# A change to a kernel

A Trainium2 kernel in raw Bass. Each change is traced through the code before it is run; then its result is given, and at the end why.

## The inputs

From the reference program:

~~~python
D_MODEL = 1024
BATCH = 1
SEQ = 256
DEPTH = 2
HEAD_DIM = 64
ROPE_THETA = 10000.0
NORM_EPS = 1e-6
Q_BLOCK = 128
D_FF = 2816
A_HEADS = 4
IDX_HEADS = 4
IDX_DIM = 64
DSA_TOPK_MAX = 256
B_HEADS = 4
MOBA_BLOCK = 256
MOBA_TOPK = 3
C_HEADS = 8
C_GROUPS = 2
C_REP = C_HEADS // C_GROUPS
CMP_BLOCK = 32
CMP_STRIDE = 16
CMP_HIDDEN = 128
SLC_BLOCK = 64
SLC_TOPN = 16
WINDOW = 512
FORCE_SCORE = 1e30
N_BRANCH = 3
A_WIDTH = A_HEADS * HEAD_DIM
B_WIDTH = B_HEADS * HEAD_DIM
C_WIDTH = C_HEADS * HEAD_DIM
IN_SIZES = (A_WIDTH, 2 * HEAD_DIM, IDX_HEADS * IDX_DIM, IDX_DIM, IDX_HEADS, 3 * B_WIDTH, C_WIDTH, 6 * C_GROUPS * HEAD_DIM, 3 * C_HEADS, N_BRANCH * D_MODEL)
IN_COLS = sum(IN_SIZES)
kernel_name = 'hybrid_dsa_moba_nsa_macaron'
_drawn_inputs = setup_inputs
def setup_inputs(seed: int = 0) -> dict:
    key = jax.random.key(seed)
    k = jax.random.split(key, 22)
    L, D = DEPTH, D_MODEL
    def nrm(kk, shape, fan_in):
        return jax.random.normal(kk, shape, jnp.float32) * (fan_in ** -0.5)
    def gain(kk, shape):
        return 1.0 + 0.05 * jax.random.normal(kk, shape, jnp.float32)
    cmp_in = CMP_BLOCK * HEAD_DIM
    return {
        'x': jax.random.normal(k[0], (BATCH, SEQ, D), jnp.float32),
        'ffn1_norm': gain(k[1], (L, D)),
        'ffn1_w_gate': nrm(k[2], (L, D, D_FF), D),
        'ffn1_w_up': nrm(k[3], (L, D, D_FF), D),
        'ffn1_w_down': nrm(k[4], (L, D_FF, D), D_FF),
        'mix_norm': gain(k[5], (L, D)),
        'w_in': nrm(k[6], (L, D, IN_COLS), D),
        'cmp_pos_k': 0.1 * jax.random.normal(k[7], (L, CMP_BLOCK, HEAD_DIM), jnp.float32),
        'cmp_w1_k': nrm(k[8], (L, cmp_in, CMP_HIDDEN), cmp_in),
        'cmp_w2_k': nrm(k[9], (L, CMP_HIDDEN, HEAD_DIM), CMP_HIDDEN),
        'cmp_pos_v': 0.1 * jax.random.normal(k[10], (L, CMP_BLOCK, HEAD_DIM), jnp.float32),
        'cmp_w1_v': nrm(k[11], (L, cmp_in, CMP_HIDDEN), cmp_in),
        'cmp_w2_v': nrm(k[12], (L, CMP_HIDDEN, HEAD_DIM), CMP_HIDDEN),
        'w_branch_a': nrm(k[13], (L, A_WIDTH, D), A_WIDTH),
        'w_branch_b': nrm(k[14], (L, B_WIDTH, D), B_WIDTH),
        'w_branch_c': nrm(k[15], (L, C_WIDTH, D), C_WIDTH),
        'w_out': nrm(k[16], (L, D, D), D),
        'ffn2_norm': gain(k[17], (L, D)),
        'ffn2_w_gate': nrm(k[18], (L, D, D_FF), D),
        'ffn2_w_up': nrm(k[19], (L, D, D_FF), D),
        'ffn2_w_down': nrm(k[20], (L, D_FF, D), D_FF),
        'final_norm': gain(k[21], (D,)),
    }
def setup_inputs(seed=0):
    import zlib
    import numpy as np
    out = dict(_drawn_inputs(seed))
    spreads = {}
    factors = {'cmp_pos_k': 8.0}
    for name, (base, spread) in spreads.items():
        noise = np.random.default_rng([zlib.crc32(name.encode()), seed]).standard_normal(out[name].shape)
        drawn = base * np.exp(spread * noise) if base else spread * noise
        out[name] = jnp.asarray(drawn.astype(out[name].dtype))
    for name, factor in factors.items():
        out[name] = (out[name] * factor).astype(out[name].dtype)
    return out
~~~

## The kernel

This version passes the check below. Parts that the changes do not touch are left out, as marked.

~~~python
from contextlib import ExitStack
import numpy as np
import concourse.bass as bass
from concourse import mybir
F32 = mybir.dt.float32
F32R = mybir.dt.float32r
BF16 = mybir.dt.bfloat16
ALU = mybir.AluOpType
ACT = mybir.ActivationFunctionType
AX_X = mybir.AxisListType.X
ds = bass.ds
P = 128
SEQ, D, DFF, DEPTH = 256, 1024, 2816, 2
NT = SEQ // P
KD = D // P
HD = 64
EPS = 1e-6
ATT_SCALE = HD ** -0.5
IDX_SCALE = (4 * HD) ** -0.5
TOPK = SEQ // 4
NCMP, CMP_STRIDE, CMP_BLOCK = 15, 16, 32
CPAD = 16
# ... lines 23 to 30 left out
SLAB = 2048
FSTEP = 256
NSTEP = DFF // FSTEP
FFN_SLABS = 3 * NSTEP
MIX_SLABS = 33
LAYER_SLABS = 2 * FFN_SLABS + MIX_SLABS
# ... lines 37 to 40 left out
NQB, NKB, NRB = 10, 8, 18
# ... lines 42 to 57 left out
ENDS = ["B", "W0", "W1", "A"]
SLOTS = [0, 1, 2, 3, 4, 5, 6, None, 7, None]
def pair_at(e):
    return SLOTS[e] if 0 <= e < len(SLOTS) else None
# ... lines 62 to 67 stand in the diff
          w_branch_a, w_branch_b, w_branch_c, w_out, ffn2_w_gate, ffn2_w_up, ffn2_w_down, final_norm,
          rows_dram, cos_t, sin_t, out):
    ctx = ExitStack()
    with ctx:
        def sb(name, shape, dt=F32):
            return ctx.enter_context(nc.sbuf_tensor(name, shape, dt))
        def sem(name):
            return ctx.enter_context(nc.semaphore(name))
        raw = sb("raw", [P, 3, SLAB])
# ... lines 77 to 79 left out
        ht_hi = sb("ht_hi", [P, KD, SEQ], F32R)
        ht_lo = sb("ht_lo", [P, KD, SEQ], F32R)
        at_hi = sb("at_hi", [P, 2, SEQ], F32R)
        at_lo = sb("at_lo", [P, 2, SEQ], F32R)
        scr = sb("scr", [P, 4 * SEQ])
# ... lines 85 to 88 left out
        gr = sb("gates", [P, NT * 3 * D])
# ... lines 90 to 99 left out
        w1 = [[v.rearrange("p (j c) -> p j c", j=8) for v in halves] for halves in
              ((w1_k[:, :], gr[:, 512:1536]),
               (prob_all[:, 1024:2048], p_t[:, 0:2, :].rearrange("p f c -> p (f c)")))]
        pc_t = w1_k[:, 0:SEQ]
        qn_t = prob[:, 1, 512:1536].rearrange("p (b c) -> p b c", b=4)
        bt_hi = sb("bt_hi", [P, 2, SEQ], F32R)
        bt_lo = sb("bt_lo", [P, 2, SEQ], F32R)
# ... lines 107 to 112 stand in the diff
        ident_b = sb("ident_b", [P, P], BF16)
        fold = sb("fold", [P, 64])
        cmask = sb("cmask", [P, NT, SEQ])
        cmask_b = sb("cmask_b", [P, NT, SEQ], BF16)
# ... lines 117 to 123 left out
        msq = sb("msq", [P, NT])
        mhalf = sb("mhalf", [P, NT])
        rstd = sb("rstd", [P, NT])
# ... lines 127 to 141 left out
        ps = ctx.enter_context(nc.psum_tensor("ps", [P, 8, 512], F32))
# ... lines 143 to 152 left out
        raw_in = [sem(f"raw_in{n}") for n in range(3)]
        hi_done = sem("hi_done")
        lo_done = sem("lo_done")
        slab_used = sem("slab_used")
        waited = sem("waited")
        x_in_sb = [sem(f"x_in{n}") for n in range(3)]
        zeros_in = sem("zeros_in")
        first_in = [sem(f"first_in{n}") for n in range(len(FIRST) - 3)]
        first_hi = sem("first_hi")
        first_lo = sem("first_lo")
        warmed = sem("warmed")
        rows_in = sem("rows_in")
        tables_in = sem("tables_in")
        setup_pe = sem("setup_pe")
        setup_v = sem("setup_v")
        setup_g = sem("setup_g")
        setup_w = sem("setup_w")
        w1_in = [sem(f"w1_in{v}") for v in range(2)]
        compressed_ps = sem("compressed_ps")
        x_new = sem("x_new")
        xt_ps = sem("xt_ps")
        hth = sem("hth")
        htl = sem("htl")
        ssq_done = sem("ssq_done")
        rstd_ready = sem("rstd_ready")
        sub_out = sem("sub_out")
# ... lines 179 to 198 left out
        o_ps = sem("o_ps")
        heads_hi = sem("heads_hi")
        ot_ps = sem("ot_ps")
        ot_h = sem("ot_h")
# ... lines 203 to 208 stand in the diff
        def first_bank(f):
            return 6 if f else 4
        def of(s):
            return s if isinstance(s, tuple) else (0, s)
        def slot(s):
            return of(s)[1] % 3
        def wait_raw(eng, l, s):
            i, c = of(s)
            eng.wait_ge(raw_in[c % 3], l * (32 * LAYER_SLABS // 3) + i * 32 + 32 * (c // 3 + 1))
        def wait_used(eng, l, s):
            i, c = of(s)
            eng.wait_ge(slab_used, l * LAYER_SLABS + i * 3 + (c + 1 + 3))
        def wait_hi(eng, l, s):
            i, c = of(s)
            eng.wait_ge(hi_done, l * LAYER_SLABS + i * 3 + c + 1)
        def wait_lo(eng, l, s):
            i, c = of(s)
            eng.wait_ge(lo_done, l * LAYER_SLABS + i * 3 + c + 1 + 3)
        def piece_cols(p):
            return slice(p[1] * 512, (p[1] + p[2]) * 512)
        def apart(eng):
            eng.sem_inc(waited, 1)
# ... lines 231 to 257 left out
        HID_T, K_OUT, V_OUT = slice(256, 320), slice(320, 352), slice(352, 416)
# ... lines 259 to 274 left out
        def copy_fill(copy, f):
            bank = 4 + f % 4
            if f >= len(FILLS):
                v = f - len(FILLS)
                src = ps[:, bank, :].rearrange("p (g c) -> p g c", g=2)
# ... lines 280 to 289 left out
            if k0 == k1:
                copy(q_t[:, b0:b0 + 2, :].rearrange("p b c -> p (b c)"), ps[:, bank, :], ATT_SCALE if k0 == "qs" else 1.0)
                return
            for j, (kind, b) in enumerate(FILLS[f][1:]):
                src = ps[:, bank, j * SEQ:(j + 1) * SEQ]
                if kind == "k":
                    copy(k_t[:, b, :], src, 1.0)
                else:
                    copy(q_t[:, b, :], src, ATT_SCALE if kind == "qs" else 1.0)
        def load_x(eng, n):
# ... lines 300 to 311 stand in the diff
            count = [0]
            def step(ins, name=None):
                count[0] += 1
                ins.then_inc(v_step, 1)
# ... lines 316 to 327 left out
            def convert_piece(p):
                s, c = p[0], piece_cols(p)
                if p[:2] in PIECE:
                    dve.wait_ge(first_in[PIECE[p[:2]]], 32)
                    dve.wait_ge(first_hi, PIECE[p[:2]] + 1)
                else:
                    wait_raw(dve, 0, s)
                    wait_hi(dve, 0, s)
                nc.vector.tensor_tensor(wlo[:, s, c], raw[:, s, c], whi[:, s, c].bitcast(F32), ALU.subtract)\
# ... lines 337 to 344 stand in the diff
                                                   ALU.subtract).then_inc(htl, 1)
            def residual(l, n, bank0, factor, last_slab, banks=None):
                for g in range(4):
                    if g == 2 and banks:
                        convert(l, last_slab + 2)
                        prep(l, n + 1, banks, [0])
                    half, t = g // 2, g % 2
                    if g < 3:
                        dve.wait_ge(sub_out, (l * 3 + n) * 3 + g + 1)
                    else:
                        wait_used(dve, l, last_slab)
                    xv = x[:, t, half * 512:(half + 1) * 512]
                    nc.vector.scalar_tensor_tensor(xv, ps[:, bank0 + g, :], factor, xv, ALU.mult,
                                                   ALU.add).then_inc(x_new, 1)
                if banks:
                    prep(l, n + 1, banks, [1])
            def products(l, f, i):
                r = l * 2 + f
                for t in range(NT):
# ... lines 364 to 367 left out
                    nc.vector.scalar_tensor_tensor(act[:, t, :], ps[:, bank, FSTEP:2 * FSTEP], rstd[:, t:t + 1],
                                                   sg[:, t, :], ALU.mult, ALU.mult).then_inc(act_done, 1)
            def act_rest(l, f, i):
                dve.wait_ge(ath, (l * 2 + f) * NSTEP + i + 1)
                hi, lo = act_parts(i)
                nc.vector.tensor_tensor(lo, ps[:, 2, :], hi.bitcast(F32), ALU.subtract).then_inc(atl, 1)
            def ffn(l, f):
                n, s0 = 2 * f, f * (FFN_SLABS + MIX_SLABS)
# ... lines 376 to 384 left out
                dve.wait_ge(rstd_ready, (l * 3 + n) * 3 + 3)
# ... lines 386 to 388 left out
                def one(i, end=False):
                    r, c = (0, 3 * i) if isinstance(i, int) else (i, 0)
                    convert(l, (r, s0 + c + 1))
                    convert(l, (r, s0 + c + 2))
# ... lines 393 to 395 left out
                    if not end:
                        convert(l, (r, s0 + c + 3))
                    if not isinstance(i, int):
                        act_rest(l, f, i)
# ... lines 400 to 406 stand in the diff
                dve.wait_ge(proj_done, l * 12 + 2 * u + 2)
                for c0, nh, b0, dup in ROPE[u]:
                    src = pr[:, :, c0:c0 + nh * HD].rearrange("p t (h c) -> p t h c", h=nh)
# ... lines 410 to 463 left out
            def compressed_out(l):
                dve.wait_ge(cmp_ps, l * 3 + 3)
                src = ps[:, 7, K_OUT].rearrange("p (g c) -> p g c", g=2)
# ... lines 467 to 540 left out
            def branch_out(l, br, order, pieces=range(4)):
                for g in pieces:
                    half, t = g // 2, g % 2
                    if g < 3:
                        dve.wait_ge(y_ps, l * 9 + order * 3 + g + 1)
                    else:
                        wait_used(dve, l, FFN_SLABS + (M_BR, M_BR + 2, M_BR + 3)[order])
                    dve.wait_ge(gate_ready, l * 12 + 4 * br + 2 * half + t + 1)
# ... lines 549 to 562 left out
            def mixer(l):
# ... lines 564 to 591 left out
                done = 0
# ... lines 593 to 629 left out
                branch_out(l, 0, 2, range(3, 4))
                convert(l, S + 30)
                for n in range(2, 4):
                    turned_rest(l, n)
# ... lines 634 to 641 stand in the diff
                count[0] = 0
                ffn(l, 0)
                mixer(l)
                ffn(l, 1)
# ... lines 646 to 655 stand in the diff
            def step(ins):
                n[0] += 1
                ins.then_inc(setup_g, 1)
            def own():
                pool.wait_ge(setup_g, n[0])
            step(nc.gpsimd.memset(mhalf[:, :], -0.5))
# ... lines 662 to 690 left out
            for part in x_in_sb:
                pool.wait_ge(part, 16)
            pool.sem_inc(x_new, 4)
            def norm(p):
                pool.wait_ge(ssq_done, p * NT + NT)
                apart(pool)
                nc.gpsimd.tensor_scalar(msq[:, :], ssq[:, :], 1.0 / D, EPS, ALU.mult, ALU.add).then_inc(rstd_ready, 1)
                pool.wait_ge(rstd_ready, p * 3 + 1)
                nc.gpsimd.tensor_tensor(rstd[:, :], msq[:, :], mhalf[:, :], ALU.pow).then_inc(rstd_ready, 1)
                pool.wait_ge(rstd_ready, p * 3 + 2)
                apart(pool)
                nc.gpsimd.tensor_scalar(hrstd[:, :], rstd[:, :], 0.5, None, ALU.mult).then_inc(rstd_ready, 1)
            for l in range(DEPTH):
                norm(l * 3)
                norm(l * 3 + 1)
                for w in range(6):
                    for t in range(NT):
                        pool.wait_ge(gate_t, l * 12 + 2 * w + t + 1)
                        apart(pool)
                        gv = gate[:, t, w // 2, (w % 2) * 512:(w % 2 + 1) * 512]
                        nc.gpsimd.tensor_scalar(gv, gv, 0.5, 0.5, ALU.mult, ALU.add).then_inc(gate_ready, 1)
                for g in range(4):
                    half, t = g // 2, g % 2
                    wait_step(pool, l, ("gated", 2, g))
# ... lines 715 to 737 stand in the diff
                wait_used(eng, l, (i, c - 3))
                n = slot(s)
                nc.scalar.activation(whi[:, n, 0:w], raw[:, n, 0:w], ACT.Copy).then_inc(hi_done, 1)
            def convert_piece(p):
                s, c = p[0], piece_cols(p)
                if p[:2] in PIECE:
                    eng.wait_ge(first_in[PIECE[p[:2]]], 32)
                else:
                    wait_raw(eng, 0, s)
                nc.scalar.activation(whi[:, s, c], raw[:, s, c], ACT.Copy)\
                    .then_inc(first_hi if p[:2] in PIECE else hi_done, 1)
            def squares(p):
                for t in range(NT):
                    nc.scalar.activation(p_t[:, t, :].bitcast(BF16), x[:, t, :], ACT.Square,
                                         accum_out=ssq[:, t:t + 1]).then_inc(ssq_done, 1)
            def prep(l, n, banks, blocks=range(4)):
                for k in [2 * b + j for b in blocks for j in range(2)]:
                    eng.wait_ge(xt_ps, (l * 3 + n) * 4 + k // 2 + 1)
                    src = ps[:, banks[(k // 2) % 2], (k % 2) * SEQ:(k % 2 + 1) * SEQ]
                    nc.scalar.activation(ht_hi[:, k, :], src, ACT.Copy,
                                         scale=gain(l, n, k)).then_inc(hth, 1)
                if 3 in blocks and not l == n == 0:
                    squares(l * 3 + n)
            def silu(l, f, i, first):
                r, s0 = l * 2 + f, f * (FFN_SLABS + MIX_SLABS)
                wait_used(eng, l, s0 + 1 if first else s0 + 3 * i if isinstance(i, int) else (i, s0))
                for t in range(NT):
                    if not first:
                        eng.wait_ge(act_done, r * (2 * NSTEP) + i * 2 + t - 1)
                    nc.scalar.activation(sg[:, t, :], ps[:, t + (first_bank(f) if first else 0), 0:FSTEP], ACT.Silu,
                                         scale=rstd[:, t:t + 1]).then_inc(silu_done, 1)
            def act_round(l, f, i):
                eng.wait_ge(at_ps, (l * 2 + f) * NSTEP + i + 1)
                nc.scalar.activation(act_parts(i)[0], ps[:, 2, :], ACT.Copy).then_inc(ath, 1)
            def ffn(l, f):
                n, s0 = 2 * f, f * (FFN_SLABS + MIX_SLABS)
# ... lines 774 to 787 left out
                eng.wait_ge(rstd_ready, (l * 3 + n) * 3 + 3)
# ... lines 789 to 804 left out
            def project_out(l, u):
                w = 512 if u < 5 else LASTU
                wait_used(eng, l, FFN_SLABS + (2 * u + 1 if u < 5 else 12))
                for t in range(NT):
                    nc.scalar.activation(pr[:, t, u * 512:u * 512 + w], ps[:, 2 * (u % 2) + t, 0:w], ACT.Copy,
                                         scale=rstd[:, t:t + 1]).then_inc(proj_done, 1)
            def gates(l, w):
                wait_used(eng, l, FFN_SLABS + 14 + 2 * w)
                for t in range(NT):
                    nc.scalar.activation(gate[:, t, w // 2, (w % 2) * 512:(w % 2 + 1) * 512], ps[:, t, :], ACT.Tanh,
                                         scale=hrstd[:, t:t + 1]).then_inc(gate_t, 1)
            def exps(l, e, before=None):
                pair, b = PAIRS[e], e % 2
                if pair == "I":
                    eng.wait_ge(sc_ps, l * len(PAIRS) + e + 1)
                    for t in range(NT):
                        o = prob_view(b, t).rearrange("p (j e) c -> p j e c", e=2)
                        ins = nc.scalar.activation(o, score_views(t), ACT.Relu, scale=IDX_SCALE)
                    ins.then_inc(exp_done, 1)
# ... lines 824 to 831 left out
                for t in range(NT):
# ... lines 833 to 836 left out
                    for h in range(4):
                        ins = nc.scalar.activation(prob_view(b, t)[:, h, :], score_head(t, h), ACT.Exp,
                                                   bias=nmax[:, b, 4 * t + h:4 * t + h + 1],
                                                   accum_out=den[:, b, 4 * t + h:4 * t + h + 1])
                    ins.then_inc(exp_half, 1)
            def prob_out(l, e, f):
                eng.wait_ge(pt_ps, l * PT_LAYER + fills_before(e) + f + 1)
                if PAIRS[e] == "C":
                    nc.scalar.activation(pc_t, ps[:, pt_bank(e, f), 0:SEQ], ACT.Copy).then_inc(pt_a, 1)
# ... lines 846 to 848 left out
                nc.scalar.activation(p_t[:, f, :], ps[:, pt_bank(e, f), :], ACT.Copy).then_inc(pt_a, 1)
            def heads_out(l, n):
                eng.wait_ge(o_ps, l * 6 + products_to(PAIRS.index(ENDS[n])))
                if n >= 2:
                    wait_used(eng, l, FFN_SLABS + 24)
                hi = heads_parts(n)[0]
                nc.scalar.activation(hi[:, :, :].rearrange("p j c -> p (j c)"), ps[:, heads_bank(n), :],
                                     ACT.Copy).then_inc(heads_hi, 1)
            def turned(l, n):
                k, bank = 2 * n, 4 + n
                eng.wait_ge(ot_ps, l * 4 + n + 1)
                nc.scalar.activation(ht_hi[:, k:k + 2, :].rearrange("p k c -> p (k c)"), ps[:, bank, :],
                                     ACT.Copy).then_inc(ot_h, 1)
            def mixer(l):
# ... lines 863 to 865 left out
                for m in range(2, 14):
                    convert(l, S + m, last_width.get(S + m, SLAB))
                    if m == 3:
                        eng.wait_ge(rstd_ready, (l * 3 + 1) * 3 + 3)
# ... lines 870 to 872 left out
                for f in range(0, NFILL, 2):
                    if f == T1 + 1:
                        convert(l, S + 14)
                        eng.wait_ge(proj_done, l * 12 + 12)
                        nc.scalar.activation(cgt[:, :, :], pr[:, :, C_G:C_G + 24], ACT.Tanh,
                                             scale=0.5).then_inc(cg_done, 1)
# ... lines 879 to 887 left out
                nc.scalar.activation(hid3[:, :], hid2[:, :], ACT.Tanh, scale=0.7978845608028654).then_inc(gelu_t, 1)
# ... lines 889 to 917 left out
            def warm_up():
                nc.scalar.activation(warm[:, :], mhalf[:, 0:1], ACT.Silu).then_inc(warmed, 1)
            copied = []
            eng.wait_ge(setup_g, SETUP_WARM)
            warm_up()
            for l in range(DEPTH):
# ... lines 924 to 935 stand in the diff
                nc.tensor.matmul(o, xh, wh, start=start, stop=False)
                nc.tensor.matmul(o, xh, wl, start=False, stop=False)
                return nc.tensor.matmul(o, xl, wh, start=False, stop=stop)
# ... lines 939 to 941 left out
            def prep(l, n, banks, blocks=range(4)):
                for b in blocks:
                    if l == n == 0:
                        pe.wait_ge(x_in_sb[min(b, 2)], 16)
                    else:
                        pe.wait_ge(x_new, (l * 3 + n) * 4 + 2 * (b // 2) + 2)
                    if b >= 2:
                        pe.wait_ge(htl, (l * 3 + n) * KD + 2 * (b - 1))
                    for j in range(2):
                        for t in range(NT):
                            ins = nc.tensor.transpose(ps[:, banks[b % 2], j * SEQ + t * P:j * SEQ + (t + 1) * P],
                                                      x[:, t, (2 * b + j) * P:(2 * b + j + 1) * P], ident[:, :])
                    ins.then_inc(xt_ps, 1)
            def wide(l, s, k0, nk, banks, width, kstart, kstop, first=False, n=0, halfway=None, at=2, pieces=False):
                if not pieces:
                    ready(l, s)
                wv = whi[:, slot(s), 0:nk * width].rearrange("p (k c) -> p k c", k=nk)
                wr = wlo[:, slot(s), 0:nk * width].rearrange("p (k c) -> p k c", k=nk)
                for kk in range(nk):
                    k = k0 + kk
                    if halfway and kk == at:
                        halfway()
                    if pieces and (s, kk) in PIECE:
                        pe.wait_ge(first_hi, PIECE[s, kk] + 1)
                        pe.wait_ge(first_lo, PIECE[s, kk] + 1)
                    elif pieces and kk == 2:
                        ready(l, s)
                    if first:
                        pe.wait_ge(htl, (l * 3 + n) * KD + k + 1)
                    for t in range(NT):
                        ins = three(ps[:, banks[t], 0:width], ht_hi[:, k, t * P:(t + 1) * P],
# ... lines 973 to 983 stand in the diff
                    for j in range(2):
                        ins = three(ps[:, bank0 + bank_of(g), :], hi[:, k0 + j, t * P:(t + 1) * P],
                                    lo[:, k0 + j, t * P:(t + 1) * P], wv[:, j, half * 512:(half + 1) * 512],
                                    wr[:, j, half * 512:(half + 1) * 512], start and j == 0, stop and j == 1)
                    if g == 3:
                        ins.then_inc(slab_used, 1)
                    elif signal is not None:
                        ins.then_inc(signal, 1)
            def gate_up(l, f, i, first=False, halfway=None):
                r, s0 = l * 2 + f, f * (FFN_SLABS + MIX_SLABS)
                if not first:
                    pe.wait_ge(act_done, r * (2 * NSTEP) + i * 2)
                for a in range(2):
# ... lines 997 to 999 left out
                    wide(l, s, 4 * a, 4, (b, b + 1), 512, 0, KD - 1, first, 2 * f,
                         halfway if a == 0 else None, 3 if head else 2, head)
            def turn(l, f, i):
                r = l * 2 + f
                pe.wait_ge(act_done, r * (2 * NSTEP) + i * 2 + 2)
                for j in range(2):
                    for t in range(NT):
# ... lines 1007 to 1016 stand in the diff
                s0, last = f * (FFN_SLABS + MIX_SLABS), NSTEP - 1
                banks = (2, 3) if f == 0 else (4, 5)
                if f == l == 0:
                    prep(l, 0, banks, [0, 1])
                gate_up(l, f, 0, True, lambda: prep(l, 2 * f, banks, [2, 3]))
                wide(l, s0 + 2, 0, 4, (0, 1), 512, 0, KD - 1, pieces=l == f == 0)
                turn(l, f, 0)
                wide(l, s0 + 3, 4, 4, (0, 1), 512, 0, KD - 1)
                down(l, f, 0, s0 + 4, start=True)
                turn(l, f, 1)
                with pe.Fori(2, last) as i:
                    gate_up(l, f, i)
                    down(l, f, i - 1, (i, s0 + 1))
                    turn(l, f, i)
                gate_up(l, f, last)
                down(l, f, last - 1, s0 + 3 * last + 1, between={2: lambda: turn(l, f, last)})
                if not ends(l, f):
                    n = 2 * f + 1
# ... lines 1035 to 1041 stand in the diff
                    if f % 2:
                        wait_step(pe, l, ("fill", f - 4))
                    else:
                        pe.wait_ge(fill_a, l * 7 + (f - 4) // 2 + 1)
                for j in range(2):
                    for t in range(NT):
                        cols_out = slice(j * SEQ + t * P, j * SEQ + (t + 1) * P)
                        if f < len(FILLS):
                            b = FILLS[f][0][j]
                            src = rs[:, t, b, :] if b < NRB else \
                                pr[:, t, C_Q + (b - NRB) * P:C_Q + (b - NRB + 1) * P]
                            ins = nc.tensor.transpose(ps[:, bank, cols_out], src, ident[:, :])
                        else:
                            c0 = (C_KC if f == len(FILLS) else C_VC) + j * HD
                            for p0 in (0, HD):
                                ins = nc.tensor.matmul(ps[p0:p0 + HD, bank, cols_out], pr[:, t, c0:c0 + HD],
                                                       ident[:, :], start=True, stop=True)
                ins.then_inc(fill_ps, 1)
            def compress(l):
                for v in range(2):
                    pe.wait_ge(w1_in[v], (l + 1) * 32)
                for j in range(8):
                    for half in range(2):
                        for v in range(2):
                            r0 = 2 * CPAD * (2 * half + v)
                            ins = nc.tensor.matmul(ps[r0:r0 + 2 * CPAD, 7, 0:P], cmpm[:, v, 8 * half + j, :],
                                                   w1[v][half][:, j, :], start=j == 0, stop=j == 7,
                                                   skip_group_check=True)
                ins.then_inc(compressed_ps, 1)
            def scores(l, e):
# ... lines 1072 to 1079 left out
                if pair == "C":
                    for t in range(NT):
# ... lines 1082 to 1084 left out
                        for j in range(4):
                            ins = nc.tensor.matmul(ps[:, 4, t * P + 32 * j:t * P + 32 * j + 32],
# ... lines 1087 to 1089 left out
                    ins.then_inc(sc_ps, 1)
                    return
                for t, bank in ((0, 4), (1, 2), (1, 3)):
                    nk = (t + 1) * P
# ... lines 1094 to 1102 left out
                for n, (h, t) in enumerate(SCORE_ORDER):
                    nk = (t + 1) * P
                    row = slice(64 * (h % 2), 64 * (h % 2) + 64)
# ... lines 1106 to 1108 left out
                    ins = nc.tensor.matmul(score_head(t, h), q_t[row, qb + h // 2, t * P:(t + 1) * P],
                                           k_t[row, kb + kstep * (h // 2), 0:nk], start=opens, stop=n >= 6,
                                           skip_group_check=True)
                    if (h, t) == (3, 0):
                        ins.then_inc(odd_done, 1)
                ins.then_inc(sc_ps, 1)
            def turn_probs(l, e, f):
                pair, b = PAIRS[e], e % 2
                wait_step(pe, l, ("scaled", e, PT_FILLS[f][0]))
                if pair == "C":
                    for t in range(NT):
                        ins = nc.tensor.transpose(ps[:, 5, t * P:(t + 1) * P], prob[:, b, t * P:(t + 1) * P],
                                                  ident[:, :])
                    ins.then_inc(pt_ps, 1)
# ... lines 1123 to 1129 left out
                ins.then_inc(pt_ps, 1)
            def weighted(l, e):
# ... lines 1132 to 1155 left out
                ins.then_inc(o_ps, 1)
            def turn_z(l, *pieces):
                for n in pieces:
                    wait_step(pe, l, ("z", 1 if n < 2 else 3))
                    for j in range(2):
                        for t in range(NT):
                            k = 2 * n + j
                            ins = nc.tensor.transpose(ps[:, 4 + n, j * SEQ + t * P:j * SEQ + (t + 1) * P],
                                                      gate[:, t, 0, k * P:(k + 1) * P], ident[:, :])
                    ins.then_inc(ot_ps, 1)
            def mixer(l):
                S = FFN_SLABS
                for u in range(5):
                    banks = (2 * (u % 2), 2 * (u % 2) + 1)
# ... lines 1170 to 1221 left out
                tall(l, S + 25, at_hi, at_lo, 0, 0, True, True, y_ps,
                     {2: lambda: pe.wait_ge(gate_t, l * 12 + 12)}, bank_of=y_bank)
# ... lines 1224 to 1228 left out
                for a in range(4):
# ... lines 1230 to 1232 left out
                    if a == 0:
                        tall(l, S + 29, ht_hi, ht_lo, 0, 0, True, False, None,
                             {3: lambda: wait_step(pe, l, ("gated", 0, 3))})
                    elif a < 3:
                        tall(l, S + 29 + a, ht_hi, ht_lo, 2 * a, 0, False, False)
                    else:
                        tall(l, S + 32, ht_hi, ht_lo, 6, 0, False, True, sub_out,
# ... lines 1240 to 1251 stand in the diff
            idle_matmuls(2)
            for l in range(DEPTH):
                ffn(l, 0)
                mixer(l)
                ffn(l, 1)
        @block.sync
        def _(sp):
            def load(l, s, parts):
                i, c = of(s)
                before = c - 3
                sp.wait_ge(lo_done, l * LAYER_SLABS + i * 3 + before + 1 + 3)
                for dst, src in parts:
                    sp.dma_start(dst, src).then_inc(raw_in[slot(s)], 16)
            def rows_cols(w, l, r0, nk, c0, n):
                v = w[ds(l, 1), ds(r0, nk * P), ds(c0, n)]
                return v.rearrange("a (k p) c -> p (a k) c", p=P)
            def slab(s, nk):
                return lambda w: raw[:, slot(s), 0:nk * w].rearrange("p (k c) -> p k c", k=nk)
            def load_gate_up(l, s, wg, wu, a, col):
                v = slab(s, 4)(512)
# ... lines 1272 to 1286 stand in the diff
                load(l, s, [(v[:, 0:h, :], rows_cols(w, l, r0, h, c0, n)),
                            (v[:, h:nk, :], rows_cols(w, l, r0 + h * P, nk - h, c0, n))])
            def ffn(l, f, wg, wu, wd):
                s0 = f * (FFN_SLABS + MIX_SLABS)
                i0 = 1
                if l == f == 0:
                    load_first()
                    load_gate_up(l, s0 + 3, wg, wu, 1, FSTEP)
                    load_halves(l, s0 + 4, wd, 0, 2, 0, D)
                    i0 = 2
                else:
                    for a in range(2):
                        load_gate_up(l, s0 + a, wg, wu, a, 0)
                with sp.Fori(i0, NSTEP) as i:
                    for a in range(2):
                        load_gate_up(l, (i, s0 - 1 + a), wg, wu, a, i * FSTEP)
                    load_halves(l, (i, s0 + 1), wd, i * FSTEP - FSTEP, 2, 0, D)
                if l == f == 0:
# ... lines 1305 to 1310 stand in the diff
                    load_halves(l, S + m, w_in, 512 * (m % 2), 4, 512 * (m // 2), 512)
                sp.wait_ge(ssq_done, (l * 3 + 1) * NT + NT)
                sp.wait_ge(slab_used, l * LAYER_SLABS + FFN_SLABS + 3)
                for v, a, w in ((0, 0, cmp_w1_k), (1, 0, cmp_w1_v), (1, 1, cmp_w1_v)):
                    sp.dma_start(w1[v][a], rows_cols(w, l, 8 * a * P, 8, 0, P)).then_inc(w1_in[v], 16)
                for m, k0, nk in M_LAST:
                    load_halves(l, S + m, w_in, k0 * P, nk, 5 * 512, LASTU)
                for m in (13, 14):
                    load_halves(l, S + m, w_in, 512 * (m - 13), 4, M_G, 512)
                for q in range(2, 12):
                    if q == 5:
                        sp.wait_ge(fill_ps, (l + 1) * NFILL)
                        sp.dma_start(w1[0][1], rows_cols(cmp_w1_k, l, 8 * P, 8, 0, P)).then_inc(w1_in[0], 16)
                    load_halves(l, S + 13 + q, w_in, 512 * (q % 2), 4, M_G + 512 * (q // 2), 512)
                for m, w, r0 in ((25, w_branch_b, 0), (26, w_branch_c, 0), (27, w_branch_c, 256),
                                 (28, w_branch_a, 0), (29, w_out, 0), (30, w_out, 256), (31, w_out, 512),
                                 (32, w_out, 768)):
                    load_halves(l, S + m, w, r0, 2, 0, D)
            for l in range(DEPTH):
# ... lines 1330 to 1342 stand in the diff
def rope_tables():
    half = HD // 2
    inv = np.float32(10000.0) ** (-np.arange(half, dtype=np.float32) / np.float32(half))
    ang = np.arange(SEQ, dtype=np.float32)[:, None] * inv[None, :].astype(np.float32)
# ... lines 1347 to 1363 left out
~~~

## The check

Each version is built for the chip and then run in the instruction-level simulator with its race detector on. The run must end, and the outputs must be finite and agree with the reference within bounds. A version can fail by a data race, a semaphore race, a deadlock, NaN or inf, wrong values, a read of memory that it has not written, or a refusal by the build. The simulator fills memory that was never written with NaN and refuses most reads of bytes that still belong to an earlier tile. The race detector takes semaphore waits and drains, with what follows from them, as order. Queue order serves between TensorE's matmuls and transposes, except in the row-tile case below; on another engine it does not order a compute instruction's write after an earlier compute instruction's read, whatever the distance. It also counts as data races, when nothing orders them, two engines on one PSUM bank and 32-partition quadrant, reads included; two matmuls from different row tiles of one tiling mode into one bank and quadrant; and two Pool instructions in which different Q7 cores both read or both write the same 16 partitions, the cores being counted from each operand's start partition. A wait on an engine's compute instruction covers its earlier compute instructions. Most reads of SBUF or PSUM bytes last written under another tensor's name are refused, padding included.

## Change 1, to the kernel above

~~~diff
--- before.py
+++ after.py
@@ -62,6 +62,7 @@
 FIRST = [(0, 0, 1), (0, 1, 1), (0, 2, 2), (1, 0, 1), (1, 1, 1), (1, 2, 2), (2, 0, 2), (2, 2, 2)]
 PIECE = {p[:2]: n for n, p in enumerate([p for p in FIRST if p[1] + p[2] < 4])}
 X_PARTS = ((0, 256), (256, 256), (512, 512))
+LAST_ORDER = [0, 2, 1, 3]
 V_STEPS = 220
 SETUP_WARM, SETUP_G = 1, 18
 def build(nc, x_in, ffn1_w_gate, ffn1_w_up, ffn1_w_down, w_in, cmp_w1_k, cmp_w2_k, cmp_w1_v, cmp_w2_v,
@@ -107,6 +108,7 @@
         cos_s = sb("cos_s", [P, NT, HD])
         sin_s = sb("sin_s", [P, NT, HD])
         rtmp = prob[:, 0, 0:NT * 8 * HD].rearrange("p (t h c) -> p t h c", t=NT, h=8)
+        xg = gr[:, D:3 * D].rearrange("p (m c) -> p m c", m=4)
         last_ms = sb("last_ms", [P, 2 * NT])
         warm = sb("warm", [P, 1])
         ident = sb("ident", [P, P])
@@ -203,6 +205,10 @@
         y_ps = sem("y_ps")
         zsum = sem("zsum")
         out_done = sem("out_done")
+        last_msq = sem("last_msq")
+        last_rstd = sem("last_rstd")
+        xg_done = sem("xg_done")
+        scaled_out = [sem(f"scaled_out{m}") for m in range(4)]
         at_step = {}
         def ends(l, f):
             return l == DEPTH - 1 and f == 1
@@ -300,12 +306,23 @@
             c0, w = X_PARTS[n]
             eng.dma_start(x[:, :, c0:c0 + w], x_in[:, :, c0:c0 + w].rearrange("a (t p) d -> p (a t) d", p=P))\
                 .then_inc(x_in_sb[n], 16)
+        def load_piece(eng, p):
+            s, r0, nk = p
+            v = raw[:, s, piece_cols(p)].rearrange("p (k c) -> p k c", k=nk)
+            row, col = 512 * (s % 2) + r0 * P, FSTEP * (s // 2)
+            done = first_in[PIECE[p[:2]]] if p[:2] in PIECE else raw_in[s]
+            for j, w in enumerate((ffn1_w_gate, ffn1_w_up)):
+                part = w[ds(0, 1), ds(row, nk * P), ds(col, FSTEP)].rearrange("a (k p) c -> p (a k) c", p=P)
+                eng.dma_start(v[:, :, j * FSTEP:(j + 1) * FSTEP], part).then_inc(done, 16)
         def table_loads():
             for n, w in enumerate((cmp_w2_k, cmp_w2_k, cmp_w2_v)):
                 yield w2_all[:, :, n, :], w.rearrange("l p d -> p l d")
             yield cos_s[:, :, :], cos_t.rearrange("(t p) c -> p t c", p=P)
             yield sin_s[:, :, :], sin_t.rearrange("(t p) c -> p t c", p=P)
         TABLE_DMAS = 5
+        def out_part(m):
+            half, t = LAST_ORDER[m] // 2, LAST_ORDER[m] % 2
+            return out[0, t * P:(t + 1) * P, half * 512:half * 512 + 512]
         block = ctx.enter_context(nc.Block())
         @block.vector
         def _(dve):
@@ -337,8 +354,7 @@
                     .then_inc(first_lo if p[:2] in PIECE else lo_done, 1)
             def prep(l, n, banks, blocks=range(4)):
                 for k in [2 * b + j for b in blocks for j in range(2)]:
-                    if k % 2 == 0:
-                        dve.wait_ge(hth, (l * 3 + n) * KD + k + 2)
+                    dve.wait_ge(hth, (l * 3 + n) * KD + k + 1)
                     src = ps[:, banks[(k // 2) % 2], (k % 2) * SEQ:(k % 2 + 1) * SEQ]
                     nc.vector.scalar_tensor_tensor(ht_lo[:, k, :], src, gain(l, n, k),
                                                    ht_hi[:, k, :].bitcast(F32), ALU.mult,
@@ -400,7 +416,8 @@
                 with dve.Fori(1, NSTEP - 1) as i:
                     one(i)
                 one(NSTEP - 1, ends(l, f))
-                residual(l, n, 4, 0.5, s0 + FFN_SLABS - 1, (2, 3) if not ends(l, f) else None)
+                if not ends(l, f):
+                    residual(l, n, 4, 0.5, s0 + FFN_SLABS - 1, (2, 3))
             def rope(l, u):
                 if u == 0:
                     dve.wait_ge(tables_in, TABLE_DMAS * 16)
@@ -634,8 +651,13 @@
                 for m in range(31, 34):
                     convert(l, S + m)
                 residual(l, 1, 0, 1.0, S + 32, (4, 5))
+            def mean_square(t):
+                dve.wait_ge(ssq_done, 3 * DEPTH * NT + 2 * t + 2)
+                nc.vector.scalar_tensor_tensor(msq[:, t:t + 1], last_ms[:, 2 * t:2 * t + 1], EPS,
+                                               last_ms[:, 2 * t + 1:2 * t + 2], ALU.add, ALU.add)\
+                    .then_inc(last_msq, 1)
             dve.sem_inc(lo_done, 3)
-            nc.vector.memset(scr[:, 0:512], 0.0).then_inc(zeros_in, 1)
+            nc.vector.memset(scr[:, 0:256], 0.0).then_inc(zeros_in, 1)
             dve.wait_ge(setup_pe, 1)
             nc.vector.tensor_copy(cols[:, :], ps[:, 0, 0:112]).then_inc(setup_v, 1)
             for l in range(DEPTH):
@@ -646,10 +668,36 @@
                 assert count[0] == V_STEPS, count[0]
             gf = gr[:, 0:D]
             dve.wait_ge(setup_w, 16)
-            for t in range(NT):
-                dve.wait_ge(rstd_ready, 3 * DEPTH * 3 + 3 + 2 * t)
-                nc.vector.scalar_tensor_tensor(x[:, t, :], x[:, t, :], rstd[:, t:t + 1], gf, ALU.mult,
-                                               ALU.mult).then_inc(x_new, 1)
+            n_last = ((DEPTH - 1) * 3 + 2) * 3
+            def cols_of(m):
+                half = LAST_ORDER[m] // 2
+                return slice(half * 512, half * 512 + 512)
+            def last_residual(m):
+                if m < 3:
+                    dve.wait_ge(sub_out, n_last + m + 1)
+                else:
+                    wait_used(dve, DEPTH - 1, LAYER_SLABS - 1)
+                xv = x[:, LAST_ORDER[m] % 2, cols_of(m)]
+                nc.vector.scalar_tensor_tensor(xv, ps[:, 4 + LAST_ORDER[m], :], 0.5, xv, ALU.mult, ALU.add)\
+                    .then_inc(x_new, 1)
+            def weigh(m):
+                dve.wait_ge(x_new, 3 * DEPTH * 4 + m + 1)
+                nc.vector.tensor_tensor(xg[:, m, :], x[:, LAST_ORDER[m] % 2, cols_of(m)], gf[:, cols_of(m)],
+                                        ALU.mult).then_inc(xg_done, 1)
+            last_residual(0)
+            weigh(0)
+            last_residual(1)
+            weigh(1)
+            mean_square(0)
+            last_residual(2)
+            dve.wait_ge(last_rstd, 1)
+            nc.vector.tensor_scalar(xg[:, 0, :], xg[:, 0, :], rstd[:, 0:1], None, ALU.mult).then_inc(scaled_out[0], 1)
+            last_residual(3)
+            weigh(2)
+            mean_square(1)
+            dve.wait_ge(last_rstd, 2)
+            nc.vector.scalar_tensor_tensor(xg[:, 3, :], x[:, 1, 512:D], rstd[:, 1:2], gf[:, 512:D], ALU.mult,
+                                           ALU.mult).then_inc(scaled_out[3], 1)
         @block.gpsimd
         def _(pool):
             n = [0]
@@ -715,23 +763,15 @@
                     a, b = (gate[:, t, br, half * 512:(half + 1) * 512] for br in (1, 2))
                     nc.gpsimd.tensor_tensor(a, a, b, ALU.add).then_inc(zsum, 1)
                 norm(l * 3 + 2)
-            p = 3 * DEPTH
-            pool.wait_ge(ssq_done, p * NT + 2)
-            apart(pool)
-            nc.gpsimd.tensor_scalar(msq[:, :], last_ms[:, 0:2], EPS, None, ALU.add).then_inc(rstd_ready, 1)
             for t in range(NT):
-                pool.wait_ge(ssq_done, p * NT + 3 + t)
-                pool.wait_ge(rstd_ready, p * 3 + 1 + 2 * t)
-                c = slice(t, t + 1)
-                nc.gpsimd.tensor_tensor(msq[:, c], msq[:, c], last_ms[:, 2 + t:3 + t], ALU.add)\
-                    .then_inc(rstd_ready, 1)
-                pool.wait_ge(rstd_ready, p * 3 + 2 + 2 * t)
-                nc.gpsimd.tensor_tensor(rstd[:, c], msq[:, c], mhalf[:, c], ALU.pow).then_inc(rstd_ready, 1)
+                pool.wait_ge(last_msq, t + 1)
+                nc.gpsimd.tensor_tensor(rstd[:, t:t + 1], msq[:, t:t + 1], mhalf[:, t:t + 1], ALU.pow)\
+                    .then_inc(last_rstd, 1)
         @block.scalar
         def _(eng):
-            load_x(eng, 0)
             eng.dma_start(rows[:, :], rows_dram).then_inc(rows_in, 16)
             load_x(eng, 1)
+            load_piece(eng, FIRST[1])
             def convert(l, s, w=SLAB):
                 wait_raw(eng, l, s)
                 i, c = of(s)
@@ -924,12 +964,20 @@
                 ffn(l, 0)
                 mixer(l)
                 ffn(l, 1)
-            for g in range(4):
+            for m, g in enumerate(LAST_ORDER):
                 half, t = g // 2, g % 2
-                eng.wait_ge(x_new, 3 * DEPTH * 4 + g + 1)
+                eng.wait_ge(x_new, 3 * DEPTH * 4 + m + 1)
                 nc.scalar.activation(p_t[:, t, half * 256:(half + 1) * 256].bitcast(BF16),
                                      x[:, t, half * 512:(half + 1) * 512], ACT.Square, scale=D ** -0.5,
-                                     accum_out=last_ms[:, g:g + 1]).then_inc(ssq_done, 1)
+                                     accum_out=last_ms[:, m:m + 1]).then_inc(ssq_done, 1)
+            for m in (1, 2):
+                t = LAST_ORDER[m] % 2
+                eng.wait_ge(last_rstd, t + 1)
+                eng.wait_ge(xg_done, m + 1)
+                nc.scalar.activation(xg[:, m, :], xg[:, m, :], ACT.Copy, scale=rstd[:, t:t + 1])\
+                    .then_inc(scaled_out[m], 1)
+            eng.wait_ge(scaled_out[2], 1)
+            eng.dma_start(out_part(2), xg[:, 2, :]).then_inc(out_done, 16)
         @block.tensor
         def _(pe):
             def three(o, xh, xl, wh, wl, start, stop):
@@ -973,11 +1021,12 @@
                                     ht_lo[:, k, t * P:(t + 1) * P], wv[:, kk, :], wr[:, kk, :],
                                     k == kstart, k == kstop)
                 ins.then_inc(slab_used, 1)
-            def tall(l, s, hi, lo, k0, bank0, start, stop, signal=None, between={}, bank_of=lambda g: g):
+            def tall(l, s, hi, lo, k0, bank0, start, stop, signal=None, between={}, bank_of=lambda g: g,
+                     order=range(4)):
                 ready(l, s)
                 wv = whi[:, slot(s), :].rearrange("p (j c) -> p j c", j=2)
                 wr = wlo[:, slot(s), :].rearrange("p (j c) -> p j c", j=2)
-                for g in range(4):
+                for g in order:
                     half, t = g // 2, g % 2
                     if g in between:
                         between[g]()
@@ -1007,10 +1056,10 @@
                         ins = nc.tensor.transpose(ps[:, 2, j * SEQ + t * P:j * SEQ + (t + 1) * P],
                                                   act[:, t, j * P:(j + 1) * P], ident[:, :])
                 ins.then_inc(at_ps, 1)
-            def down(l, f, i, s, start=False, between={}):
+            def down(l, f, i, s, start=False, between={}, order=range(4)):
                 pe.wait_ge(atl, (l * 2 + f) * NSTEP + i + 1)
                 if isinstance(i, int) and i == NSTEP - 1:
-                    tall(l, s, ht_hi, ht_lo, KD - 2, 4, False, True, sub_out, between)
+                    tall(l, s, ht_hi, ht_lo, KD - 2, 4, False, True, sub_out, between, order=order)
                 else:
                     tall(l, s, at_hi, at_lo, 0, 4, start, False, None, between)
             def ffn(l, f):
@@ -1035,7 +1084,7 @@
                     down(l, f, last, s0 + FFN_SLABS - 1, between={3: lambda: prep(l, n, (2, 3), [0])})
                     prep(l, n, (2, 3), [1])
                 else:
-                    down(l, f, last, s0 + FFN_SLABS - 1)
+                    down(l, f, last, s0 + FFN_SLABS - 1, order=LAST_ORDER)
             def fill(l, f):
                 bank = 4 + f % 4
                 if f >= 4:
@@ -1240,12 +1289,12 @@
                              {3: lambda: prep(l, 2, (4, 5), [0])})
                 prep(l, 2, (4, 5), [1])
             def idle_matmuls(n):
-                z = scr[:, 0:512].bitcast(BF16)
+                z = scr[:, 0:256].bitcast(BF16)
                 for _ in range(n):
                     nc.tensor.matmul(ps[:, 7, :], z[:, 0:P], z[:, 0:512], start=True, stop=True)
             pe.sem_inc(slab_used, 3)
             pe.wait_ge(zeros_in, 1)
-            idle_matmuls(6)
+            idle_matmuls(4)
             pe.wait_ge(rows_in, 16)
             pe.wait_ge(setup_g, 5)
             nc.tensor.transpose(ps[:, 0, 0:112], rows[:, :], ident[0:112, 0:112]).then_inc(setup_pe, 1)
@@ -1272,15 +1321,12 @@
                 load(l, s, [(v[:, :, 0:FSTEP], rows_cols(wg, l, 512 * a, 4, col, FSTEP)),
                             (v[:, :, FSTEP:], rows_cols(wu, l, 512 * a, 4, col, FSTEP))])
             def load_first():
+                load_x(sp, 0)
                 for p in FIRST:
-                    s, r0, nk = p
                     if p == (1, 0, 1):
                         load_x(sp, 2)
-                    v = slab(s, 4)(512)[:, r0:r0 + nk, :]
-                    row, col = 512 * (s % 2) + r0 * P, FSTEP * (s // 2)
-                    done = first_in[PIECE[p[:2]]] if p[:2] in PIECE else raw_in[s]
-                    sp.dma_start(v[:, :, 0:FSTEP], rows_cols(ffn1_w_gate, 0, row, nk, col, FSTEP)).then_inc(done, 16)
-                    sp.dma_start(v[:, :, FSTEP:], rows_cols(ffn1_w_up, 0, row, nk, col, FSTEP)).then_inc(done, 16)
+                    if p != FIRST[1]:
+                        load_piece(sp, p)
             def load_halves(l, s, w, r0, nk, c0, n):
                 v = slab(s, nk)(n)
                 h = nk // 2
@@ -1305,6 +1351,10 @@
                     for dst, src in table_loads():
                         sp.dma_start(dst, src).then_inc(tables_in, 16)
                 load_halves(l, s0 + FFN_SLABS - 1, wd, DFF - FSTEP, 2, 0, D)
+                if ends(l, f):
+                    sp.wait_ge(x_new, (l * 3 + 2) * 4 + 4)
+                    sp.dma_start(gr[:, 0:D], final_norm.rearrange("(a d) -> a d", a=1).broadcast_to([P, D]))\
+                        .then_inc(setup_w, 16)
             def mixer(l):
                 S = FFN_SLABS
                 for m in range(10):
@@ -1330,13 +1380,10 @@
                 ffn(l, 0, ffn1_w_gate, ffn1_w_up, ffn1_w_down)
                 mixer(l)
                 ffn(l, 1, ffn2_w_gate, ffn2_w_up, ffn2_w_down)
-            sp.wait_ge(x_new, 3 * DEPTH * 4 + 1)
-            sp.dma_start(gr[:, 0:D], final_norm.rearrange("(a d) -> a d", a=1).broadcast_to([P, D]))\
-                .then_inc(setup_w, 16)
-            for t in range(NT):
-                sp.wait_ge(x_new, 3 * DEPTH * 4 + 4 + t + 1)
-                sp.dma_start(out[0, t * P:(t + 1) * P, :], x[:, t, :]).then_inc(out_done, 16)
-            sp.wait_ge(out_done, NT * 16)
+            for m in (0, 1, 3):
+                sp.wait_ge(scaled_out[m], 1)
+                sp.dma_start(out_part(m), xg[:, m, :]).then_inc(out_done, 16)
+            sp.wait_ge(out_done, 4 * 16)
 _INS = ["x", "ffn1_w_gate", "ffn1_w_up", "ffn1_w_down", "w_in", "cmp_w1_k", "cmp_w2_k", "cmp_w1_v", "cmp_w2_v",
         "w_branch_a", "w_branch_b", "w_branch_c", "w_out", "ffn2_w_gate", "ffn2_w_up", "ffn2_w_down", "final_norm"]
 _ROWS = ["ffn1_norm", "mix_norm", "ffn2_norm", "cmp_pos_k", "cmp_pos_v"]
~~~

### Trace

1. The diff, in order.
   - `LAST_ORDER = [0, 2, 1, 3]`: order of the final output quarters.
   - `xg`: a view of `gr[:, D:3*D]`, four pieces of 512 columns.
   - Semaphores `last_msq`, `last_rstd`, `xg_done`, `scaled_out[0..3]`.
   - `load_piece` is factored out; `out_part` names an output quarter.
   - DVE `prep`: the wait on `hth` changes from `k + 2` at even k to `k + 1` at every k; banks `banks[(k // 2) % 2]`.
   - DVE `ffn`: no `residual` at the end of the last layer.
   - `mean_square`; memset of `scr` shrinks to 256 columns.
   - DVE tail: `last_residual`, `weigh`, scaling into `xg`.
   - Pool tail: only the two `pow` instructions remain.
   - ACT: `load_x(0)` leaves, `load_piece(FIRST[1])` arrives; the tail squares in `LAST_ORDER`, scales pieces 1 and 2, stores piece 2.
   - PE: `tall` and `down` take `order`; idle matmuls shrink.
   - SP: `load_x(0)` arrives, `final_norm` loads earlier, stores come from `xg`.

2. `xg` shape and last users. Columns 1024 to 3072 are 2048, which is 4 × 512 and lies within `NT * 3 * D` = 6144. The region was gate storage, used in the mixer by Pool sums, DVE gating and the DMA into `w1`. The last output needs `x_new` past 24, after the layer-1 mixer residual, which follows the PE products built on all gated data. Some readers of these columns stand in lines left out; nothing printed contradicts that chain.

3. `load_piece`. For `FIRST[1] = (0, 1, 1)`: `raw[:, 0, 512:1024]`, row 128, col 0, semaphore `first_in[1]`, two DMAs of 16. The consumers wait `first_in[...]` for 32. For (2, 2, 2): row 256, col 256, `raw_in[2]` gets 32. SP skips exactly `FIRST[1]`, so every piece is loaded once, and x part 0 is loaded once on SP. Counts agree.

4. DVE `prep`, first trip, l = n = 0, banks (2, 3). PE transposes k = 0 and k = 1 into bank 2: columns `j * SEQ + t * P`, j = 0 filling 0 to 256 and j = 1 filling 256 to 512. One `xt_ps` increment covers both. ACT runs `eng.wait_ge(xt_ps, ... + k // 2 + 1)`, the same value 1 for k = 0 and k = 1, then `nc.scalar.activation(ht_hi[:, k, :], src, ACT.Copy, ...).then_inc(hth, 1)`. So ACT reads bank 2 columns 0:256, then bank 2 columns 256:512, with no wait on `htl` between them.

5. Question: may DVE read bank 2 while ACT is still reading it? In the old code DVE at k = 0 waited `hth` ≥ 2, so both ACT reads had completed before its first read, and k = 1 needed no further wait. In the new code DVE at k = 0 waits `hth` ≥ 1. That covers ACT's read for k = 0 only. DVE then reads `ps[:, 2, 0:256]` over all 128 partitions, and ACT's k = 1 activation reads `ps[:, 2, 256:512]` over the same partitions.

6. Does any other edge order these two? ACT k = 1 depends on `xt_ps`, already met, and on nothing from DVE. DVE k = 0 depends on `hth` ≥ 1 alone, beyond waits both engines passed earlier. Neither direction is ordered. The columns are disjoint, but the Trainium skill's PSUM page states that a collision is by bank and 32-partition quadrant rather than by address, and that a ScalarE read against a VectorE read raises it also at disjoint columns. The check counts exactly this, reads included.

7. A middle trip: k = 4, bank 2 again. PE transposes for b = 2 wait `htl` for 2, meaning DVE has finished k = 0 and 1, so bank reuse is ordered. Then ACT k = 4 and k = 5 read the two halves and DVE k = 4 waits `hth` ≥ 5, leaving ACT k = 5 loose again. Last trip: k = 6 waits 7 and ACT k = 7 reads bank 3 unordered against it. The fault recurs at each even k of every `prep`, with banks (4, 5) and others alike.

8. Final counts. `x_new` holds 4 from Pool plus 5 × 4 = 24 before the last residual; `last_residual` yields 25 to 28. `sub_out` waits are 16, 17, 18, matching groups 0, 2, 1 in the PE order, and group 3 increments `slab_used`. Banks read are 4, 6, 5, 7, matching `bank0 + bank_of(g)`. These agree.

9. Deadlock in the tail? DVE issues residuals 0 and 1, `mean_square(0)` waits `ssq_done` 14, met by the ACT squares at `x_new` 25 and 26. Pool `pow` follows `last_msq` 1. DVE has already issued residual 2 before waiting `last_rstd` 1. ACT squares 2 and 3 need 27 and 28; `mean_square(1)` waits 16. ACT scaling then waits `last_rstd` 1 with `xg_done` 2, and 2 with 3, given by `weigh(1)` and `weigh(2)`. No cycle.

10. Same-engine reads in the tail. `weigh(m)` waits `x_new` 24 + m + 1. The scaling of `xg[:, 0, :]` follows `last_rstd` 1, which descends from `mean_square(0)`, issued after `weigh(0)`. The final piece reads x written by residual 3, covered through `ssq_done` 16. `rstd` is rewritten after DVE's last products and ACT's last Silu, both earlier than the increments waited for. Operands `[P, 1]` in SBUF are legal; Pool touches no PSUM.

11. Values. Squares use `scale=D ** -0.5`, columns `2t` and `2t + 1` of `last_ms` hold row block t because m = 0, 1 are t = 0 and m = 2, 3 are t = 1. `EPS` is added once. `out_done` totals four DMAs, 64. The load of `final_norm` waits `x_new` 24, after the mixer's use of `gr[:, 0:D]`.

12. Idle matmuls. `scr[:, 0:256].bitcast(BF16)` gives 512 elements, all zeroed by the 256-column memset; both uses of the function read only those.

13. Weighing. The tail, the loads and the counts hold on the printed lines. The relaxed `hth` wait leaves an ACT read and a DVE read of one PSUM bank unordered at the first `prep`, long before the tail runs, and no line closes it. The forecast is a data race reported as a PSUM bank conflict between the Scalar and Vector engines.

Verdict before the run: it fails with a data race (chance of passing: 4 in 100).

### Result

The version failed with a data race.

~~~text
PsumBankConflict: PSUM bank conflict (core 0): DVE READ(ps) and the earlier Activation READ(ps) both use PSUM bank 2, partitions 0-31, and nothing orders them: the earlier instruction is Activation instruction #8 and engine DVE is only synchronized with Activation instructions through #7.
Prior Instruction I-1941 : ACT Activation wait:S[xt_ps]>=1 out=[dt.float32r@ht_hi_set+256:[[2048, 128], [1, 256]]] in=[dt.float32@ps_set+1280:[[4096, 128], [1, 256]], 0, dt.float32@cols_set+1:[[112, 128], [1, 1]], 0] func=ActivationFunctionType.Copy  update:S[hth]++1
Current Instruction I-60 : DVE TensorScalarPtr wait:S[hth]>=1 out=[dt.float32r@ht_lo_set:[[2048, 128], [1, 256]]] in=[dt.float32@ps_set+1024:[[4096, 128], [1, 256]], dt.float32@cols_set:[[112, 128], [1, 1]], dt.float32@ht_hi_set:[[2048, 128], [1, 256]]] op0=AluOpType.mult reverse0=False op1=AluOpType.subtract reverse1=False apply_transpose=False is_tensor_scalar_addr=False is_scalar_tensor_tensor=True is_tensor_tensor_scan=False negate_second_output=False  update:S[htl]++1
~~~

## Trying a fix

Steps 4 to 6 found this fault: DVE I-60, released by S[hth]>=1, reads bank 2 columns 0:256 while ACT I-1941, instruction #8, reads columns 256:512. The repair makes DVE wait at each even k for both ACT reads, which also covers step 7's later trips.

~~~diff
--- before.py
+++ after.py
@@ -355,5 +355,6 @@
             def prep(l, n, banks, blocks=range(4)):
                 for k in [2 * b + j for b in blocks for j in range(2)]:
-                    dve.wait_ge(hth, (l * 3 + n) * KD + k + 1)
+                    if k % 2 == 0:
+                        dve.wait_ge(hth, (l * 3 + n) * KD + k + 2)
                     src = ps[:, banks[(k // 2) % 2], (k % 2) * SEQ:(k % 2 + 1) * SEQ]
                     nc.vector.scalar_tensor_tensor(ht_lo[:, k, :], src, gain(l, n, k),
~~~

At even k the wait for k + 2 puts both ACT reads of the bank before either DVE read, and PE refills that bank only after `htl`. ACT increments `hth` without waiting for the paired DVE read, so no cycle arises. No count changes. The remaining risk is a second fault in the new tail or the moved loads; the printed counts and waits there agree, so a pass is the likelier result. Chance of passing: 88 in 100.

The patched version passed the check.

The run confirms that waiting for `k + 2` at even k closes the read conflict and that no second fault stood behind it in the simulator; the patched version was not run on a chip. The patch cures the fault by taking back one hunk of the change, so DVE no longer starts `ht_lo` for even k before ACT's second read of that bank ends. The new tail and the moved loads stay, though no run tested those hunks one by one.

## Why change 1 failed

The rule, from the check's own list, is that two engines on one PSUM bank and 32-partition quadrant need an order between them, reads included, whatever their columns. Before the change, `k + 2` at even k supplied that order for both halves of the bank at once.

A chip would be harmed when the reads overlap: the PSUM page says that a ScalarE read with a VectorE read in one bank and quadrant raises `PSUM_COLLISION` and mostly returns wrong data.

The trace in hindsight. The forecast was right, and steps 4 to 6 decided it. Step 2 rested partly on left-out readers of `gr`. The failing run did not settle that, but the patched version keeps the `xg` view and the tail unchanged, and passes; the same holds for steps 8 to 12. The recurrence at later even k in step 7 was not shown by a run of its own; the patch restores `k + 2` there too.

To carry over. When a wait between two engines that use one PSUM bank is loosened, check which bank and quadrant the other engine's next access uses: accesses that nothing orders conflict in the same bank and quadrant even at disjoint columns, and even read against read.
